# A change to a kernel

A Trainium2 kernel in Tile. Each change is traced through the code before it is run; then its result is given, and at the end why.

## The inputs

From the reference program:

~~~python
D_MODEL = 1024
BATCH = 1
SEQ = 256
DEPTH = 2
WINDOWS = (128, 512, 2048)
DILATIONS = (1, 4, 16)
N_GROUPS = 3
HEADS_PER_GROUP = 8
HEAD_DIM = 128
N_ATTN_HEADS = N_GROUPS * HEADS_PER_GROUP
ATTN_OUT_WIDTH = HEADS_PER_GROUP * HEAD_DIM
QKV_WIDTH = N_GROUPS * 3 * HEADS_PER_GROUP * HEAD_DIM
NUM_BUCKETS = 32
MAX_DISTANCE = 2048
LRU_WIDTH = D_MODEL
LRU_BLOCKS = 4
LRU_BLOCK_WIDTH = LRU_WIDTH // LRU_BLOCKS
LRU_CONV_WIDTH = 4
LRU_C = 8.0
D_FF = 3 * D_MODEL
FFN_CONV_WIDTH = 3
RMS_EPS = 1e-6
NEG_INF = -1e30
N_ATTN_LAYERS = (DEPTH + 1) // 2
N_LRU_LAYERS = DEPTH // 2
DEPTH_2 = 1
CTX_LEN = 256
GRID_W = 64
N_HEADS_GDN = 4
N_HEADS_RET = 4
W_GDN = N_HEADS_GDN * HEAD_DIM
W_RET = N_HEADS_RET * HEAD_DIM
MIX_WIDTH = W_GDN + W_RET
IN_COLS = 4 * W_GDN + 4 * N_HEADS_GDN + 4 * W_RET
CONV_K = 5
CHUNK = 64
D_FF_2 = ((8 * D_MODEL + 3 * 256 - 1) // (3 * 256)) * 256
ROPE_THETA = 10000.0
ROPE_SEQ_PAIRS = 16
ROPE_ROW_PAIRS = 24
ROPE_COL_PAIRS = 24
NORM_EPS = 1e-6
def setup_inputs(seed=0):
    out = dict(first_inputs(seed))
    for name, value in second_inputs(seed + 1).items():
        if name != "x":
            out[name + "_2"] = value
    return out
def setup_inputs(seed=0):
    import zlib
    import numpy as np
    out = dict(_drawn_inputs(seed))
    spreads = {}
    factors = {'lru_ga_b': 8.0,
     'lru_gx_b': 8.0,
     'ada_b_2': 3.05,
     'norm_mix_g_2': 3.425,
     'norm_ffn_g_2': 3.069,
     'gdn_a_log_2': 3.271,
     'gdn_norm_g_2': 8.0,
     'ret_norm_g_2': 6.952}
    for name, (base, spread) in spreads.items():
        noise = np.random.default_rng([zlib.crc32(name.encode()), seed]).standard_normal(out[name].shape)
        drawn = base * np.exp(spread * noise) if base else spread * noise
        out[name] = jnp.asarray(drawn.astype(out[name].dtype))
    for name, factor in factors.items():
        out[name] = (out[name] * factor).astype(out[name].dtype)
    return out
~~~

## The kernel

This version passes the check below. Parts that the changes do not touch are left out, as marked.

~~~python
from contextlib import ExitStack
import numpy as np
import concourse.bass as bass
# ... lines 4 to 9 stand in the diff
PSUM = bass.MemoryType.PSUM
DRAM = bass.MemoryType.DRAM
SEQ = 256
KT = 8
HEADS = 8
NH = 4
# ... lines 16 to 21 left out
SX = 32.0
# ... lines 23 to 27 left out
QSCALE = 128 ** -0.5
TS = (slice(0, 128), slice(128, 256))
# ... lines 30 to 45 left out
class K:
    def __init__(self, tc, ctx, d):
# ... lines 48 to 51 left out
        self.wf = pool("wf", 5)
        self.ws = pool("ws", 10)
        self.act = pool("act", 1)
        self.row = pool("row", 2)
        self.ps = pool("ps", 1, space=PSUM)
# ... lines 57 to 60 left out
        nc.sync.dma_start(self.vec, d["vec"])
        self.ident = self.const.tile([128, 128], F32, name="ident")
        nc.sync.dma_start(self.ident, d["ident"])
        self.one = self.const.tile([128, 1], F32, name="one")
# ... lines 65 to 73 stand in the diff
        while self.credit[name] > 0 and q:
            try:
                self.credit[name] -= next(q[0])
            except StopIteration:
                q.pop(0)
    def v(self, name, i=0, n=None):
        o, m = VEC[name]
        return self.vec[:, o + i:o + i + (m - i if n is None else n)]
    def split(self, hi, lo, src, scale):
        nc = self.nc
        nc.scalar.activation(hi, src, AF.Copy, scale=scale)
        nc.vector.scalar_tensor_tensor(lo, src, scale, hi, op0=ALU.mult, op1=ALU.subtract)
# ... lines 86 to 89 left out
            f = self.wf.tile([128, CH], F32, name="wf")
            nc.sync.dma_start(f, src[:, c:c + CH])
            hi = self.ws.tile([128, CH], F16, name="wh")
# ... lines 93 to 97 left out
        f = self.wf.tile([128, CH], F32, name="wf")
# ... lines 99 to 102 left out
        (sh, sl), (mh, ml) = st, mv
        nc.tensor.matmul(acc, sh, mh, start=start, stop=False, skip_group_check=True)
        nc.tensor.matmul(acc, sh, ml, start=False, stop=False, skip_group_check=True)
        nc.tensor.matmul(acc, sl, mh, start=False, stop=stop, skip_group_check=True)
    def mm(self, acc, st, mv, start=True, stop=True):
        self.nc.tensor.matmul(acc, st, mv, start=start, stop=stop, skip_group_check=True)
    def tile_fm(self, acc, chunk, h, start=True):
# ... lines 110 to 112 left out
    def spread(self, col, out=None):
        n = col.shape[-1]
        bc = self.ps.tile([128, n, 128], F32, name="stat") if out is None else out
# ... lines 116 to 118 left out
    def rstd(self, st, n):
        nc = self.nc
        m = st.shape[-1]
        s = self.row.tile([128, 8], F32, name="std")
        nc.scalar.activation(s[:, :m], st, AF.Sqrt, scale=1.0 / n, bias=self.eps)
        r = self.row.tile([128, 8], F32, name="rstd")
        nc.vector.reciprocal(r[:, :m], s[:, :m])
        return r[:, :m]
    def sumsq(self, src, scale=1.0):
# ... lines 128 to 134 stand in the diff
            yield st
    def pre_norm(self, gain, shift=None, src=None, dst=None):
        nc = self.nc
        src = self.x if src is None else src
        for st in self.sumsq(src if callable(src) else lambda k: src[:, k]):
            pass
        r = self.spread(self.rstd(st, 1024))
        if dst is None:
            dst = self.act.tile([128, 2, KT, SEQ], F16, name="h")
        hh, hl = dst[:, 0], dst[:, 1]
        for k in range(KT):
            t = self.row.tile([128, SEQ], F32, name="hn", bufs=3)
# ... lines 147 to 151 left out
    def lazy_norm(self, gain, shift=None):
        nc = self.nc
        h = self.act.tile([128, 2, KT, SEQ], F16, name="h")
        gs = self.row.tile([128, KT], F32, name="gs")
        nc.vector.tensor_scalar(gs, gain, SX, None, op0=ALU.mult)
# ... lines 157 to 165 left out
    def accs(self):
        return [self.ps.tile([128, 2, SEQ], F32, name=f"acc{i}") for i in range(4)]
    def post_norm(self, accs, gain, scale):
        nc = self.nc
        gs = self.row.tile([128, KT], F32, name="gs")
        nc.vector.tensor_scalar(gs, gain, scale, None, op0=ALU.mult)
# ... lines 172 to 182 left out
    def project_out(self, accs, src, mv, order=range(KT), fill=None):
# ... lines 184 to 192 left out
    def attention(self):
        nc, tc, d = self.nc, self.tc, self.d
        with ExitStack() as ctx:
            sb = ctx.enter_context(tc.tile_pool(name="at", bufs=2))
            one = ctx.enter_context(tc.tile_pool(name="at1", bufs=1))
            dr = ctx.enter_context(tc.tile_pool(name="atd", bufs=1, space=DRAM))
# ... lines 199 to 227 left out
    def bias_table(self, one, dr):
# ... lines 229 to 234 left out
        rows = dr.tile([24, 384], F32, name="rows")
# ... lines 236 to 242 left out
    def head_bias(self, sb, rows, h):
        tab = sb.tile([128, 3, 256], F32, name="tab")
        src = bass.AP(tensor=rows.tensor, offset=rows.offset + h * 384, ap=[[1, 128], [8 * 384, 3], [1, 256]])
# ... lines 246 to 248 left out
    def head(self, h, s, sb, hx, tab, vv, oh, ol):
# ... lines 250 to 264 left out
        sc = QSCALE / (SX * SX)
        a = slice(None)
        p0 = self.ps.tile([128, 3, 128], F32, name="acc0")
        for g in range(3):
            self.mm3(p0[:, g], pair(q, a, g, TS[0]), pair(k, a, g, TS[0]), g == 0, g == 2)
        nc.vector.scalar_tensor_tensor(lg0, p0, sc, rev(0, 3, 128), op0=ALU.mult, op1=ALU.add)
# ... lines 271 to 274 left out
        p2 = self.ps.tile([128, 256], F32, name="acc2")
# ... lines 276 to 278 left out
        for i, lg in enumerate((lg0, lg1)):
# ... lines 280 to 294 left out
        po = self.ps.tile([128, SEQ], F32, name="acc3")
# ... lines 296 to 300 left out
    def ffn(self, nff, src, h, evac, sp, accs, fill=0.0, tail=4):
# ... lines 302 to 320 left out
    def conv_ffn(self, layer):
        nc, tc, d = self.nc, self.tc, self.d
        with ExitStack() as ctx:
            sb = ctx.enter_context(tc.tile_pool(name="ff", bufs=2))
# ... lines 325 to 331 left out
            def evac(j, u):
                gv = sb.tile([128, 2, SEQ], F32, name="gv")
# ... lines 334 to 336 left out
                for s in range(2):
                    w = s * 24 + j
                    nc.scalar.activation(gv[:, s], u[:, s], AF.Identity, scale=cw[:, 2, w:w + 1],
                                         bias=cb[:, w:w + 1])
# ... lines 341 to 343 left out
                ge = sb.tile([128, SEQ], F32, name="ge")
# ... lines 345 to 368 left out
    def lru(self):
        nc, tc, d = self.nc, self.tc, self.d
        with ExitStack() as ctx:
            sb = ctx.enter_context(tc.tile_pool(name="lr", bufs=2))
            one = ctx.enter_context(tc.tile_pool(name="lr1", bufs=1))
# ... lines 374 to 387 left out
            ge = one.tile([128, KT, SEQ], F32, name="lge")
# ... lines 389 to 404 left out
            for half in range(2):
                us, qs = [], []
                for m in range(half * 4, half * 4 + 4):
# ... lines 408 to 413 left out
                    for w in range(2):
# ... lines 415 to 419 left out
                        nc.scalar.activation(t, acc, AF.Tanh, scale=0.5, bias=hb[:, w * 8 + m:w * 8 + m + 1])
                        th.append(t)
                    u = sb.tile([128, SEQ], F32, name="lu", bufs=4)
                    nc.scalar.activation(u, th[0], AF.Tanh, scale=m2[:, m:m + 1], bias=m2[:, m:m + 1])
                    nc.vector.scalar_tensor_tensor(hs[:, m], th[1], 1.0, xb[:, m], op0=ALU.add, op1=ALU.mult)
                    rc = sb.tile([128, SEQ], F32, name="rc")
                    nc.vector.tensor_scalar(rc, u, 1.0, None, op0=ALU.add)
                    nc.vector.reciprocal(rc, rc)
# ... lines 428 to 435 stand in the diff
                    u, q = us[i], qs[i]
                    nc.scalar.activation(q, q, AF.Sqrt)
                    nc.vector.tensor_tensor(q, q, hs[:, m], op=ALU.mult)
                    nc.vector.tensor_tensor_scan(hs[:, m], u, q, 0.0, op0=ALU.mult, op1=ALU.add)
                    nc.vector.tensor_tensor(hs[:, m], hs[:, m], ge[:, m], op=ALU.mult)
# ... lines 441 to 452 left out
        raw = self.wf.tile([128, CH], F32, name="wf")
        nc.sync.dma_start(raw, self.d[name].to_broadcast([128, CH]))
        cs = pool.tile([128, CH], F32, name="s" + name)
        nc.scalar.activation(cs, raw, AF.Tanh, scale=0.5)
        nc.vector.scalar_tensor_tensor(cs, cs, 1.0, raw, op0=ALU.add, op1=ALU.mult)
        return cs
    def ada_blocks(self, blocks, pairs, pool):
        nc = self.nc
        junk = pool.tile([128, CH], F16, name="junk", bufs=1)
        for b in blocks:
            w = self.wf.tile([128, CH], F32, name="wf")
# ... lines 464 to 467 left out
            yield float(len(pairs))
        s = slice(blocks[0], blocks[-1] + 1)
        for _, dst in pairs:
            nc.vector.tensor_tensor(dst[:, s], dst[:, s], self.v("adab", blocks[0], len(blocks)), op=ALU.add)
    def setup2(self):
        nc, d, c = self.nc, self.d, self.const
        self.mod = c.tile([128, 48], F32, name="mod")
# ... lines 475 to 487 stand in the diff
        nc.vector.tensor_scalar(self.cw2, self.v("cw2").rearrange("p (a b) -> p a b", a=5), INV, None, op0=ALU.mult)
        self.coef = c.tile([128, 8], F32, name="coef")
        nc.scalar.activation(self.coef, self.v("alog"), AF.Exp)
        nc.vector.tensor_scalar(self.coef[:, 0:4], self.coef[:, 0:4], -1.0, None, op0=ALU.mult)
        self.lg = c.tile([128, 8], F32, name="lg")
        lp = self.log1p_exp(self.v("rdl"), 8)
        nc.vector.tensor_scalar(self.lg, self.v("rdl"), 0.0, None, op0=ALU.min)
        nc.vector.tensor_tensor(self.lg, self.lg, lp, op=ALU.subtract)
        self.S = c.tile([128, 8, 128], F32, name="S")
        self.R = c.tile([128, 2, NH, 128], F32, name="R")
    def group(self, name):
        src = self.d["w_in"][["q", "k", "v", "z", "rq", "rk", "rv", "rg"].index(name)]
        return self.weights(src[:, 0:2 * CH]) + self.weights(src[:, 2 * CH:])
# ... lines 501 to 508 stand in the diff
            o = (k % 2) * 512 + i * 128
            self.mm3(acc, pair(chunks[k // 2], slice(None), slice(o, o + 128)), pair(h, slice(None), k),
                     k == 0, k == KT - 1)
        return acc
    def group_tm(self, chunks, h, t):
        acc = self.bank([128, 512])
# ... lines 515 to 519 left out
    def conv_group(self, name, gi, h, norm, extra=1.0):
        nc = self.nc
        dst = self.s1.tile([128, NH, SEQ], F32, name="gk" if name == "k" else "gv")
        chunks = self.group(name)
        for i in range(NH):
            acc = self.group_fm(chunks, h, i)
            w = gi * 4 + i
            o = dst[:, i]
            nc.scalar.activation(o, acc, AF.Copy, scale=self.cw2[:, 2, w:w + 1])
            for s, j in ((slice(2, 256), slice(0, 254)), (slice(1, 256), slice(0, 255)),
                         (slice(0, 255), slice(1, 256)), (slice(0, 254), slice(2, 256))):
                tap = 2 + j.start - s.start
                nc.vector.scalar_tensor_tensor(o[:, s], acc[:, j], self.cw2[:, tap, w:w + 1], o[:, s],
                                               op0=ALU.mult, op1=ALU.add)
            th = self.row.tile([128, SEQ], F32, name="th")
            nc.scalar.activation(th, o, AF.Tanh, scale=0.5)
            nc.vector.scalar_tensor_tensor(o, th, 1.0, o, op0=ALU.add, op1=ALU.mult)
            yield 2.7
# ... lines 538 to 544 stand in the diff
            r = self.rstd(st, 4)
            yield 1.8
            for i in range(0, NH, 2):
                bc = self.spread(r[:, i * 2:i * 2 + 4], self.up.tile([128, 4, 128], F32, name="u"))
                nc.vector.scalar_tensor_tensor(dst[:, i:i + 2], dst[:, i:i + 2], 0.5 * extra,
                                               bc.rearrange("p (a b) -> p a b", a=2), op0=ALU.mult, op1=ALU.mult)
                yield 1.0
        return dst
    def token_major(self, src, name, scale=1.0):
        nc = self.nc
        dst = self.s2.tile([128, 2, NH, 128], F32, name="t" + name)
# ... lines 556 to 562 left out
    def gates(self, h):
# ... lines 564 to 572 left out
        beta = self.s1.tile([128, 2, 8], F32, name="beta")
        nc.scalar.activation(beta, p[:, :, 8:16], AF.Tanh, scale=0.5 * INV)
        nc.vector.tensor_scalar(beta, beta, 0.5, 0.5, op0=ALU.mult, op1=ALU.add)
        yield 1.6
        lp = self.log1p_exp(xa.rearrange("p a b -> p (a b)"), 16)
        gs = self.s1.tile([128, 2, 8], F32, name="gs")
        nc.vector.scalar_tensor_tensor(gs.rearrange("p a b -> p (a b)"), xa.rearrange("p a b -> p (a b)"), 0.0, lp,
                                       op0=ALU.max, op1=ALU.add)
        for t in range(2):
# ... lines 582 to 709 stand in the diff
            for dd in range(2):
                t = step if dd == 0 else 1 - step
                c = t * 2 + dd
                el, ek, sc = sm[:, c, 1, 4:8], sm[:, c, 2, 0:4], sm[:, c, 2, 4:8]
                S = self.S[:, dd * 4:dd * 4 + 4]
                zero = not lat and step == 0
                be = beta[:, t, dd * 4:dd * 4 + 4]
# ... lines 717 to 723 stand in the diff
                        self.mm(p[:, i], k[:, i, TS[t]], S[:, i], i == 0, True)
                    z = self.tmp()
                    for i in range(NH):
# ... lines 727 to 752 stand in the diff
                    if zero:
                        nc.scalar.activation(S, p, AF.Copy)
                    else:
# ... lines 756 to 762 stand in the diff
        pos = self.s0.tile([128, 2, 2], F32, name="rpos")
        nc.sync.dma_start(pos, self.d["rpos"])
        ch = self.group("rk")
# ... lines 766 to 773 left out
            a = self.s0.tile([128, NH, 128], F32, name="e1")
# ... lines 775 to 786 left out
        for dd in range(2):
            p = self.up.tile([128, NH, 128], F32, name="u")
            for t in range(2):
                e = self.s0.tile([128, 4], F32, name="rz")
                nc.vector.tensor_scalar(e, self.lg[:, dd * 4:dd * 4 + 4], pos[:, dd, t:t + 1], None, op0=ALU.mult)
                nc.scalar.activation(e, e, AF.Exp)
                kz = self.s0.tile([128, NH, 128], F32, name="z")
                nc.vector.tensor_tensor(kz, rk[:, t], b3(e), op=ALU.mult)
                for i in range(NH):
                    self.mm(p[:, i], kz[:, i], rv[:, t, i], t == 0 and i == 0, t == 1)
                yield 1.0
# ... lines 798 to 814 stand in the diff
        ch = self.group(name)
        dst = side.tile([128, NH, SEQ], F32, name="l" + name)
        if not hasattr(self, "ropel"):
            self.ropel = side.tile([128, 2, SEQ], F32, name="ropel")
            nc.sync.dma_start(self.ropel, self.d["rope_lat"])
        for i in range(NH):
            acc = self.group_fm(ch, h, i)
            sw = self.row.tile([128, SEQ], F32, name="hn", bufs=3)
            nc.scalar.activation(sw[0:64], acc[64:128], AF.Copy, scale=INV * scale)
            nc.scalar.activation(sw[64:128], acc[0:64], AF.Copy, scale=INV * scale)
            nc.vector.scalar_tensor_tensor(dst[:, i], acc, INV * scale, self.ropel[:, 0], op0=ALU.mult, op1=ALU.mult)
            nc.vector.tensor_tensor(sw, sw, self.ropel[:, 1], op=ALU.mult)
            nc.vector.tensor_tensor(dst[:, i], dst[:, i], sw, op=ALU.add)
            yield 2.7
        return dst
# ... lines 830 to 836 stand in the diff
            nc.vector.scalar_tensor_tensor(dst[:, i], dst[:, i], 1.0, acc, op0=ALU.add, op1=ALU.mult)
            yield 2.7
        return dst
    def retention(self, h, ys):
        nc, side = self.nc, self.s3
        rq = yield from self.rope_fm("rq", h, 1.0)
        rk = yield from self.rope_fm("rk", h, QSCALE)
        ch = self.group("rv")
        rv = side.tile([128, 2, NH, 128], F32, name="rv")
        for t in range(2):
            acc = self.group_tm(ch, h, t)
# ... lines 848 to 854 stand in the diff
                self.mm(s[:, t], rk[:, i, TS[t]], rq[:, i], t == 0, True)
            pt = self.tmq().rearrange("p (t a) b -> p t (a b)", t=2)
            nc.vector.tensor_tensor(pt[:, 0], s[:, 0], self.decay[:, i, 128:384], op=ALU.mult)
            nc.vector.tensor_tensor(pt[:, 1], s[:, 1], self.decay[:, i, 0:256], op=ALU.mult)
            o = self.bank([128, SEQ])
# ... lines 860 to 879 stand in the diff
            nc.vector.scalar_tensor_tensor(oc[:, i], oc[:, i], self.hg[:, 1:2], sg[:, i], op0=ALU.mult, op1=ALU.mult)
            yield 0.9
        self.finish(st, oc, ys, 4)
        yield 2.0
    def finish(self, st, oc, ys, base):
# ... lines 885 to 891 left out
    def gdn_out(self, sz, ys):
        nc, side = self.nc, self.s3
        st = self.ps.tile([128, 8], F32, name="stat")
        oc = self.s2.tile([128, NH, SEQ], F32, name="y")
        for t in range(2):
            sq = self.tmp().rearrange("p a b -> p (a b)")
            nc.scalar.activation(sq, self.o[t].rearrange("p a b -> p (a b)"), AF.Square)
            for i in range(NH):
                c = i * 2 + t
                self.mm(st[:, c:c + 1], sq[:, i * 128:i * 128 + 128], self.one, t == 0 and i == 0, True)
            nc.vector.scalar_tensor_tensor(oc[:, :, TS[t]], self.o[t], self.hg[:, 0:1], sz[:, :, TS[t]],
                                           op0=ALU.mult, op1=ALU.mult)
        self.finish(st, oc, ys, 0)
    def lat_mod(self, shift, scale, gain, dst):
        nc = self.nc
        nc.vector.scalar_tensor_tensor(dst, scale, 1.0, gain, op0=ALU.add, op1=ALU.mult)
        return dst, shift
    def ctx_norm(self):
        nc = self.nc
        gs, sh = self.lat_mod(self.cmod[:, 0:8], self.cmod[:, 8:16], self.v("nmg"), self.cgs)
        hc = self.s1.tile([128, 2, KT, SEQ], F16, name="hc")
        def src(k):
# ... lines 914 to 916 left out
        self.pre_norm(gs, sh, src=src, dst=hc)
        self.hc = (hc[:, 0], hc[:, 1])
        yield 4.0
    def ctx_early(self):
        h = self.hc
        self.cb = yield from self.gates(h)
# ... lines 923 to 928 stand in the diff
                next(gen)
            except StopIteration as e:
                return e.value
    def first_block(self, todo):
        tc = self.tc
        if self.second:
            self.s1 = self.ctx.enter_context(tc.tile_pool(name="s1", bufs=1))
# ... lines 936 to 947 left out
        if self.second:
            self.s2 = self.ctx2.enter_context(tc.tile_pool(name="s2", bufs=1))
# ... lines 950 to 952 left out
        self.fill(1e9)
    def block2(self):
        nc, tc, d = self.nc, self.tc, self.d
        self.s3 = self.ctx2.enter_context(tc.tile_pool(name="s3", bufs=1))
        tables = self.ret_tables()
        gs, sh = self.lat_mod(self.mod[:, 0:8], self.mod[:, 8:16], self.v("nmg"), self.cgs)
# ... lines 959 to 975 stand in the diff
        self.gate_add(accs, self.mod[:, 16:24], INV)
        self.ctx2.close()
        with ExitStack() as ctx:
            sb = ctx.enter_context(tc.tile_pool(name="f2", bufs=2))
            self.ffp = ctx.enter_context(tc.tile_pool(name="f2p", bufs=6))
            gs, sh = self.lat_mod(self.mod[:, 24:32], self.mod[:, 32:40], self.v("nfg"), self.cgs)
            h = self.pre_norm(gs, sh)
# ... lines 983 to 999 left out
    def gate_add(self, accs, gate, scale):
        nc = self.nc
        gs = self.row.tile([128, KT], F32, name="gs")
        nc.vector.tensor_scalar(gs, gate, scale, None, op0=ALU.mult)
        for m in range(KT):
            nc.vector.scalar_tensor_tensor(self.x[:, m], accs[m // 2][:, m % 2], gs[:, m:m + 1], self.x[:, m],
                                           op0=ALU.mult, op1=ALU.add)
# ... lines 1007 to 1016 stand in the diff
    if k.second:
        k.setup2()
    k.first_block(todo)
    if k.second:
        k.block2()
    k.store(out)
def t5_bucket(dist):
    max_exact = 16
    dd = np.maximum(dist, 1).astype(np.float64)
# ... lines 1026 to 1035 left out
def constants():
# ... lines 1037 to 1039 left out
    for g in range(3):
        for u in range(384):
            dist = u - 127
            if dist >= 0 and dist % DILATIONS[g] == 0 and dist <= WINDOWS[g]:
                hot[t5_bucket(np.array(dist)), g, u] = 1.0
            else:
                hot[32, g, u] = -1e30
# ... lines 1047 to 1059 stand in the diff
    c["rope_lat"] = np.stack([np.concatenate([cos, cos], 1).T, np.concatenate([-sin, sin], 1).T], axis=1)
    cos, sin = rope_angles(i, np.zeros(256), np.zeros(256))
    t = np.stack([np.concatenate([cos, cos], 1), np.concatenate([sin, sin], 1)], axis=1)
# ... lines 1063 to 1069 stand in the diff
    return np.ascontiguousarray(np.asarray(a).reshape(-1, n, 128).transpose(2, 0, 1).reshape(128, -1))
def ktiles(w):
    k, n = w.shape
    return w.reshape(k // 128, 128, n).transpose(1, 0, 2)
def layout(i):
    i = {k: np.asarray(v) for k, v in i.items()}
    d = constants()
    d["x"] = ktiles(i["x"][0].T)
    d["ctx"] = ktiles(i["ctx_2"][0].T)
# ... lines 1079 to 1094 left out
    blocks = np.empty((4, 6, 128, 3072), np.float32)
# ... lines 1096 to 1132 left out
~~~

## The check

Each version is built for the chip and then run in the instruction-level simulator with its race detector on. The run must end, and the outputs must be finite and agree with the reference within bounds. A version can fail by a data race, a semaphore race, a deadlock, NaN or inf, wrong values, a read of memory that it has not written, or a refusal by the build. The simulator fills memory that was never written with NaN and refuses most reads of bytes that still belong to an earlier tile. Tile gives a tile its slot at its first write; tiles of one tag take their slots in the order in which the code first writes them, while other ready work may be reordered; a deadlock over slots is found when the kernel is built. The race detector takes semaphore waits and drains, with what follows from them, as order. Queue order serves between TensorE's matmuls and transposes, except in the row-tile case below; on another engine it does not order a compute instruction's write after an earlier compute instruction's read, whatever the distance. It also counts as data races, when nothing orders them, two engines on one PSUM bank and 32-partition quadrant, reads included; two matmuls from different row tiles of one tiling mode into one bank and quadrant; and two Pool instructions in which different Q7 cores both read or both write the same 16 partitions, the cores being counted from each operand's start partition. A wait on an engine's compute instruction covers its earlier compute instructions. Most reads of SBUF or PSUM bytes last written under another tensor's name are refused, padding included.

## Change 1, to the kernel above

~~~diff
--- before.py
+++ after.py
@@ -4,6 +4,7 @@
 from concourse import mybir
 F32 = mybir.dt.float32
 F16 = mybir.dt.float16
+BF16 = mybir.dt.bfloat16
 AF = mybir.ActivationFunctionType
 ALU = mybir.AluOpType
 AX = mybir.AxisListType
@@ -65,9 +66,9 @@
         nc.gpsimd.memset(self.one, 1.0)
         self.eps = self.const.tile([128, 1], F32, name="eps")
         nc.gpsimd.memset(self.eps, EPS)
-        self.fillers = {"main": [], "ada": []}
-        self.credit = {"main": 0.0, "ada": 0.0}
-        self.lat, self.turn = False, 0
+        self.fillers = {"main": [], "ada": [], "lat": []}
+        self.credit = {"main": 0.0, "ada": 0.0, "lat": 0.0}
+        self.lat, self.q_done, self.turn, self.gturn = False, False, 0, 0
     def fill(self, budget, name="main"):
         q = self.fillers[name]
         self.credit[name] = min(self.credit[name], 0.0) + budget
@@ -128,7 +129,7 @@
         nc = self.nc
         st = self.ps.tile([128, 2], F32, name="stat")
         for k in range(KT):
-            sq = self.row.tile([128, SEQ], F32, name="sq", bufs=4)
+            sq = self.row.tile([128, SEQ], F32, name="sq", bufs=3)
             nc.scalar.activation(sq, src(k), AF.Square, scale=scale)
             for t in range(2):
                 self.mm(st[:, t:t + 1], sq[:, TS[t]], self.one, k == 0 and t == 0, k == KT - 1)
@@ -428,8 +429,7 @@
                     q = sb.tile([128, SEQ], F32, name="lq", bufs=4)
                     nc.vector.scalar_tensor_tensor(q, u, 0.0, rc, op0=ALU.max, op1=ALU.mult)
                     nc.vector.tensor_tensor(q, q, rc, op=ALU.mult)
-                    nc.vector.tensor_scalar(u, u, -1.0, 1.0, op0=ALU.mult, op1=ALU.add)
-                    nc.vector.tensor_tensor(u, u, rc, op=ALU.mult)
+                    nc.vector.tensor_scalar(u, rc, 2.0, -1.0, op0=ALU.mult, op1=ALU.add)
                     us.append(u)
                     qs.append(q)
                 for i, m in enumerate(range(half * 4, half * 4 + 4)):
@@ -475,13 +475,19 @@
         self.cmod = c.tile([128, 16], F32, name="cmod")
         self.tri = c.tile([128, 2, 128], F32, name="tri")
         nc.sync.dma_start(self.tri, d["tri"])
-        self.masks = c.tile([128, 5, 128], F32, name="masks")
+        self.masks = c.tile([128, 4, 128], F32, name="masks")
+        self.maskb = c.tile([128, 2, 128], BF16, name="maskb")
+        self.identb = c.tile([128, 128], BF16, name="identb")
         self.cgs = c.tile([128, KT], F32, name="cgs")
         self.hg = c.tile([128, 2], F32, name="hg")
         nc.vector.tensor_scalar(self.hg, self.vec[:, VEC["gng"][0]:VEC["gng"][0] + 2], 0.5 * INV, None, op0=ALU.mult)
         nc.sync.dma_start(self.masks, d["masks"])
+        big = self.row.tile([128, SEQ], F32, name="sq", bufs=3)
+        nc.sync.dma_start(big, d["big"])
+        nc.scalar.activation(self.maskb, big.rearrange("p (a b) -> p a b", a=2), AF.Copy)
+        nc.scalar.activation(self.identb, self.ident, AF.Copy)
         self.wab = (c.tile([128, 128], F16, name="wabh"), c.tile([128, 128], F16, name="wabl"))
-        wab = self.row.tile([128, SEQ], F32, name="sq", bufs=4)[:, 0:128]
+        wab = self.row.tile([128, SEQ], F32, name="sq", bufs=3)[:, 0:128]
         nc.sync.dma_start(wab, d["w_ab"])
         self.split(self.wab[0], self.wab[1], wab, SW)
         self.cw2 = c.tile([128, 5, 12], F32, name="cw2")
@@ -501,8 +507,9 @@
     def bank(self, shape):
         if not self.lat:
             return self.up.tile(shape, F32, name="u")
-        self.turn ^= 1
-        return self.ps.tile(shape, F32, name=f"acc{2 + self.turn}")
+        self.turn += 1
+        n = self.turn % 2 + 2 if self.q_done else self.turn % 4
+        return self.ps.tile(shape, F32, name=f"acc{n}")
     def group_fm(self, chunks, h, i):
         acc = self.bank([128, SEQ])
         for k in range(KT):
@@ -538,7 +545,7 @@
         if norm:
             st = self.ps.tile([128, 8], F32, name="stat")
             for i in range(NH):
-                sq = self.row.tile([128, SEQ], F32, name="sq", bufs=4)
+                sq = self.row.tile([128, SEQ], F32, name="sq", bufs=3)
                 nc.scalar.activation(sq, dst[:, i], AF.Square)
                 for t in range(2):
                     self.mm(st[:, i * 2 + t:i * 2 + t + 1], sq[:, TS[t]], self.one, i == 0 and t == 0, True)
@@ -582,128 +589,164 @@
             nc.vector.tensor_tensor(gs[:, t], gs[:, t], self.coef, op=ALU.mult)
         return beta, gs
     def gb(self, shape=(128, NH, 128)):
-        if self.lat:
+        self.gturn += 1
+        if self.lat and self.gturn % 3:
             return self.up.tile(list(shape), F32, name="u")
         return self.ps.tile(list(shape), F32, name="g")
     def tmq(self):
         return self.s3.tile([128, NH, 128], F32, name="tmq", bufs=2)
     def tmp(self):
-        return self.s2.tile([128, NH, 128], F32, name="tmp", bufs=6)
-    def gdn(self, k, v, beta, gs, q=None):
+        return self.s2.tile([128, NH, 128], F32, name="tmp", bufs=5)
+    def scale_heads(self, dst, src, cols):
+        for i in range(NH):
+            self.nc.scalar.activation(dst[:, i], src[:, i], AF.Copy, scale=cols[:, i:i + 1])
+    def cumul(self, gs, t, dd, mask):
+        g = self.gb()
+        for i in range(NH):
+            self.mm(g[:, i], gs[:, t, dd * 4 + i:dd * 4 + i + 1].to_broadcast([128, 128]), self.tri[:, dd], i == 0, True)
+        return g, lambda: self.mm(g, self.identb, self.maskb[:, mask:mask + 1].to_broadcast([128, NH, 128]), False, True)
+    def decays(self, beta, gs):
+        nc = self.nc
+        sm = self.s2.tile([128, 4, 4, 8], F32, name="sm")
+        p = self.ps.tile([128, 4, 8], F32, name="stat")
+        for c in range(4):
+            t, dd = c // 2, c % 2
+            src = gs[:, t, dd * 4:dd * 4 + 4]
+            self.mm(p[:, c, 0:4], self.tri[:, dd], src, c == 0, True)
+            self.mm(p[:, c, 4:8], self.one.to_broadcast([128, 128]), src, False, True)
+        nc.vector.tensor_copy(sm[:, :, 0], p)
+        nc.vector.tensor_scalar(sm[:, :, 3, 0:4], sm[:, :, 0, 0:4], -1.0, None, op0=ALU.mult)
+        nc.vector.tensor_tensor(sm[:, :, 2, 0:4], sm[:, :, 0, 4:8], sm[:, :, 0, 0:4], op=ALU.subtract)
+        for dd in range(2):
+            sgn = 1.0 if dd == 0 else -1.0
+            e = lambda i, s: sm[:, dd::2, i, s]
+            nc.scalar.activation(e(2, slice(0, 4)), e(2, slice(0, 4)), AF.Exp, scale=sgn)
+            nc.scalar.activation(e(1, slice(0, 8)), e(0, slice(0, 8)), AF.Exp, scale=sgn)
+        nc.vector.tensor_scalar(sm[:, 0::2, 2, 4:8], sm[:, 0::2, 1, 0:4], -1.0, None, op0=ALU.mult)
+        nc.vector.scalar_tensor_tensor(sm[:, 1::2, 2, 4:8], sm[:, 1::2, 1, 0:4], -1.0, beta[:, :, 4:8],
+                                       op0=ALU.mult, op1=ALU.mult)
+        return sm
+    def blocks(self, ap, size, odd):
+        v = ap.rearrange("p n (g w b) -> p n g w b", w=2, b=size)
+        return v[:, :, :, odd]
+    def merge(self, u, sl, di, dt, zt, dd):
+        nc = self.nc
+        for lv, size in enumerate((16, 32, 64)):
+            last = size == 64
+            z = self.tmp() if last else zt[lv]
+            ze = self.blocks(z, size, 0)
+            p = self.gb((128, NH, 64))
+            for i in range(NH):
+                self.mm(p[:, i], u[:, sl.start + i], self.blocks(dt, size, 0)[:, i], i == 0, True)
+            mk = self.blocks(self.masks[:, 1 + lv:2 + lv], size, 0).to_broadcast([128, NH, 64 // size, size])
+            nc.vector.tensor_tensor(ze, p.rearrange("p n (g b) -> p n g b", b=size), mk, op=ALU.mult)
+            yield 1.0
+            if not last:
+                p = self.gb((128, 2, NH, 64))
+                for i in range(NH):
+                    self.mm(p[:, 0, i], di[:, i], ze[:, i], i == 0, True)
+                for i in range(NH):
+                    self.mm(p[:, 1, i], z[:, i], self.blocks(di, size, 1)[:, i], False, True)
+                for w, o in ((0, self.blocks(dt, size, 0)), (1, self.blocks(di, size, 1))):
+                    nc.vector.tensor_tensor(o, o, p[:, w].rearrange("p n (g b) -> p n g b", b=size), op=ALU.subtract)
+                yield 1.0
+                continue
+            nc.scalar.activation(u[:, sl], di if dd == 0 else dt, AF.Copy)
+            p = self.gb((128, NH, 64))
+            rows = slice(0, 64) if dd == 0 else slice(64, 128)
+            for i in range(NH):
+                if dd == 0:
+                    self.mm(p[0:64, i], z[:, i, 0:64], di[:, i, 64:128], i == 0, True)
+                else:
+                    self.mm(p[:, i], di[:, i], z[:, i, 0:64], i == 0, True)
+            o = u[rows, sl, 64:128] if dd == 0 else u[rows, sl, 0:64]
+            nc.vector.tensor_tensor(o, o, p[rows], op=ALU.subtract)
+            yield 1.0
+    def gdn(self, k, v, beta, gs, lat=False):
         nc, s2, d = self.nc, self.s2, self.d
-        lat = q is not None
         tk = yield from self.token_major(k, "k")
         tv = yield from self.token_major(v, "v", 0.5)
-        if lat:
-            q = yield from q()
-        b3 = lambda a: a.unsqueeze(2).to_broadcast([128, NH, 128])
-        m3 = lambda i: self.masks[:, i].unsqueeze(1).to_broadcast([128, NH, 128])
         u = s2.tile([128, 16, 128], F32, name="U")
         ud = s2.tile([128, 32, 32], F32, name="ud")
         nc.gpsimd.memset(ud, 0.0)
-        sm = s2.tile([128, 4, 4, 8], F32, name="sm")
+        zt = [s2.tile([128, NH, 128], F32, name=f"z{lv}") for lv in range(2)]
+        for z in zt:
+            nc.gpsimd.memset(z, 0.0)
+        sm = self.decays(beta, gs)
         if lat:
             qe = self.s3.tile([128, 4, NH, 128], F32, name="qe")
             pq = self.s3.tile([128, 4, NH, 128], F32, name="pq")
+        yield 1.0
         for t in range(2):
             kp = self.gb()
             for i in range(NH):
                 self.mm(kp[:, i], k[:, i, TS[t]], k[:, i, TS[t]], i == 0, True)
-            kk = self.tmp()
-            nc.scalar.activation(kk, kp, AF.Copy)
-            if lat:
-                kq = self.ps.tile([128, NH, 128], F32, name="g")
-                for i in range(NH):
-                    self.mm(kq[:, i], k[:, i, TS[t]], q[:, i, TS[t]], i == 0, True)
+            kb = [self.tmp(), self.tmp()]
+            for dd in range(2):
+                self.scale_heads(kb[dd], kp, beta[:, t, dd * 4:dd * 4 + 4])
             for dd in range(2):
                 c = t * 2 + dd
-                sgn = 1.0 if dd == 0 else -1.0
-                g = self.gb()
+                g, mask = self.cumul(gs, t, dd, 0)
+                if lat:
+                    nc.scalar.activation(qe[:, c], g, AF.Exp, scale=1.0 if dd == 0 else -1.0)
+                mask()
+                e1 = pq[:, c] if lat and dd == 0 else self.tmp()
                 for i in range(NH):
-                    self.mm(g[:, i], gs[:, t, dd * 4 + i:dd * 4 + i + 1].to_broadcast([128, 128]),
-                            self.tri[:, dd], i == 0, True)
-                dg = self.tmp()
-                gc = sm[:, c, 0, 0:4]
-                nc.vector.tensor_tensor(dg, g, self.ident.unsqueeze(1).to_broadcast([128, NH, 128]), op=ALU.mult)
-                nc.vector.reduce_sum(gc, dg, axis=AX.X)
-                e1 = self.tmp()
-                for i in range(NH):
-                    nc.vector.scalar_tensor_tensor(e1[:, i], g[:, i], gc[:, i:i + 1], self.masks[:, 0],
-                                                   op0=ALU.subtract, op1=ALU.add)
-                nc.scalar.activation(e1, e1, AF.Exp)
-                last = g[:, :, 127 if dd == 0 else 0]
-                eg, el, ek, sc = (sm[:, c, 1, 0:4], sm[:, c, 1, 4:8], sm[:, c, 2, 0:4], sm[:, c, 2, 4:8])
-                nc.vector.tensor_tensor(ek, last, gc, op=ALU.subtract)
-                nc.scalar.activation(ek, ek, AF.Exp, scale=sgn)
-                nc.scalar.activation(el, last, AF.Exp, scale=sgn)
-                nc.scalar.activation(eg, gc, AF.Exp, scale=sgn)
-                if dd == 0:
-                    nc.vector.tensor_scalar(sc, eg, -1.0, None, op0=ALU.mult)
-                else:
-                    nc.vector.scalar_tensor_tensor(sc, eg, -1.0, beta[:, t, 4:8], op0=ALU.mult, op1=ALU.mult)
-                for i in range(NH):
-                    nc.vector.scalar_tensor_tensor(u[:, c * 4 + i], kk[:, i], beta[:, t, dd * 4 + i:dd * 4 + i + 1],
-                                                   e1[:, i], op0=ALU.mult, op1=ALU.mult)
-                if lat:
-                    ge = self.tmp()
-                    nc.scalar.activation(ge, g, AF.Exp, scale=sgn)
-                    nc.gpsimd.tensor_tensor(qe[:, c], q[:, :, TS[t]], ge, op=ALU.mult)
-                    if dd == 1:
-                        e1 = self.tmp()
-                        for i in range(NH):
-                            nc.vector.scalar_tensor_tensor(e1[:, i], g[:, i], gc[:, i:i + 1], self.masks[:, 1],
-                                                           op0=ALU.subtract, op1=ALU.add)
-                        nc.scalar.activation(e1, e1, AF.Exp, scale=-1.0)
-                    nc.vector.tensor_tensor(pq[:, c], kq, e1, op=ALU.mult)
-                yield 2.0
-            yield 1.0
+                    nc.scalar.activation(e1[:, i], g[:, i], AF.Exp, bias=sm[:, c, 3, i:i + 1])
+                nc.vector.tensor_tensor(u[:, c * 4:c * 4 + 4], kb[dd], e1, op=ALU.mult)
+                if lat and dd == 1:
+                    g, mask = self.cumul(gs, t, dd, 1)
+                    mask()
+                    for i in range(NH):
+                        nc.scalar.activation(pq[:, c, i], g[:, i], AF.Exp, scale=-1.0, bias=sm[:, c, 0, i:i + 1])
+                yield 3.0
         for b in range(4):
             s = slice(b * 32, b * 32 + 32)
-            nc.scalar.activation(ud[s, :, 0:16], u[s, :, s].rearrange("p n f -> p f n"), AF.Copy)
+            src = u[s, :, s].rearrange("p n f -> p f n")
+            if b % 2:
+                nc.vector.tensor_copy(ud[s, :, 0:16], src)
+            else:
+                nc.scalar.activation(ud[s, :, 0:16], src, AF.Copy)
         flat = lambda a: a.rearrange("p a b -> p (a b)")
         xt = s2.tile([128, 32, 32], F32, name="xt")
         nc.vector.transpose(flat(xt), flat(ud))
         y = s2.tile([128, 32, 32], F32, name="y")
         nc.sync.dma_start(flat(y), d["eye"].to_broadcast([128, 1024]))
         yt = s2.tile([128, 32, 32], F32, name="ud")
-        for j in range(31):
-            r, n = 31 - j, j + 1
-            o = yt[:, 0:r, 0:n]
-            nc.vector.tensor_tensor(o, xt[:, j + 1:32, j:j + 1].to_broadcast([128, r, n]),
-                                    y[:, j:j + 1, 0:n].to_broadcast([128, r, n]), op=ALU.mult)
-            nc.vector.tensor_tensor(y[:, j + 1:32, 0:n], y[:, j + 1:32, 0:n], o, op=ALU.subtract)
-            if j % 8 == 7:
-                yield 0.5
+        def at(a, row, col, dims):
+            return bass.AP(tensor=a.tensor, offset=a.offset + row * 32 + col, ap=[a.ap[0], [528, 2]] + dims)
+        for j in range(15):
+            r, n = 15 - j, j + 1
+            o = at(yt, 0, 0, [[32, r], [1, n]])
+            low = at(y, j + 1, 0, [[32, r], [1, n]])
+            nc.vector.tensor_tensor(o, at(xt, j + 1, j, [[32, r], [0, n]]), at(y, j, 0, [[0, r], [1, n]]), op=ALU.mult)
+            nc.vector.tensor_tensor(low, low, o, op=ALU.subtract)
+        yield 6.0
         w = s2.tile([128, 32, 32], F32, name="xt")
         nc.vector.transpose(flat(w), flat(y))
         w2 = s2.tile([128, 32, 32], F32, name="ud")
         nc.vector.transpose(w2, y.rearrange("p a b -> p b a"))
-        yield 0.5
-        bd = self.masks[:, 4].rearrange("p (b f) -> p b f", b=4).unsqueeze(1).to_broadcast([128, NH, 4, 32])
+        bd = self.masks[:, 0].rearrange("p (b f) -> p b f", b=4).unsqueeze(1).to_broadcast([128, NH, 4, 32])
         for c in range(4):
-            dd = c % 2
             sl = slice(c * 4, c * 4 + 4)
             di, dt = self.tmp(), self.tmp()
             for o, src in ((di, w), (dt, w2)):
                 nc.vector.tensor_tensor(o.rearrange("p n (b f) -> p n b f", b=4), bd,
                                         src[:, :, sl].rearrange("p f n -> p n f").unsqueeze(2).to_broadcast([128, NH, 4, 32]),
                                         op=ALU.mult)
-            for lv in range(2):
-                z = self.tmp()
-                p = self.gb()
+            yield from self.merge(u, sl, di, dt, zt, c % 2)
+        if lat:
+            q = self.need_q()
+            for t in range(2):
+                kq = self.gb()
                 for i in range(NH):
-                    self.mm(p[:, i], u[:, c * 4 + i], dt[:, i], i == 0, True)
-                nc.vector.tensor_tensor(z, p, m3(2 + lv), op=ALU.mult)
-                yield 1.0
-                for o, left, right in ((dt, di, z), (di, z, di)):
-                    if lv == 1 and (o is di) != (dd == 0):
-                        continue
-                    p = self.gb()
-                    for i in range(NH):
-                        self.mm(p[:, i], left[:, i], right[:, i], i == 0, True)
-                    nc.vector.tensor_tensor(o if lv == 0 else u[:, sl], o, p, op=ALU.subtract)
-                    yield 1.0
-        if lat:
+                    self.mm(kq[:, i], k[:, i, TS[t]], q[:, i, TS[t]], i == 0, True)
+                for dd in range(2):
+                    c = t * 2 + dd
+                    nc.vector.tensor_tensor(pq[:, c], kq, pq[:, c], op=ALU.mult)
+                    nc.vector.tensor_tensor(qe[:, c], q[:, :, TS[t]], qe[:, c], op=ALU.mult)
+                yield 2.0
+            self.q_done = True
             self.o = [self.ps.tile([128, NH, 128], F32, name=f"acc{t}") for t in range(2)]
         first = {0: True, 1: True}
         for step in range(2):
@@ -717,7 +760,7 @@
                 base = tv[:, t]
                 if dd == 1:
                     base = self.tmp()
-                    nc.gpsimd.tensor_tensor(base, tv[:, t], b3(be), op=ALU.mult)
+                    self.scale_heads(base, tv[:, t], be)
                 if not zero:
                     p = self.gb()
                     for i in range(NH):
@@ -727,26 +770,25 @@
                         nc.vector.scalar_tensor_tensor(z[:, i], p[:, i], sc[:, i:i + 1], base[:, i],
                                                        op0=ALU.mult, op1=ALU.add)
                     base = z
-                    yield 1.0
+                    yield 2.0
                 p = self.gb()
                 for i in range(NH):
                     self.mm(p[:, i], u[:, c * 4 + i], base[:, i], i == 0, True)
                 vn = self.tmp()
                 if dd == 0:
-                    nc.vector.tensor_tensor(vn, p, b3(be), op=ALU.mult)
+                    nc.vector.tensor_tensor(vn, p, be.unsqueeze(2).to_broadcast([128, NH, 128]), op=ALU.mult)
                 else:
                     nc.scalar.activation(vn, p, AF.Copy)
-                yield 1.0
+                yield 1.5
                 if lat:
                     o = self.o[t]
                     for i in range(NH):
                         self.mm(o[:, i], S[:, i], qe[:, c, i], first[t] and i == 0, False)
                         self.mm(o[:, i], vn[:, i], pq[:, c, i], False, not first[t])
                     first[t] = False
-                    yield 2.0
                 if not (lat and step == 1):
                     kd = self.tmp()
-                    nc.gpsimd.tensor_tensor(kd, tk[:, t], b3(ek), op=ALU.mult)
+                    self.scale_heads(kd, tk[:, t], ek)
                     p = self.gb()
                     for i in range(NH):
                         self.mm(p[:, i], kd[:, i], vn[:, i], i == 0, True)
@@ -756,7 +798,7 @@
                         for i in range(NH):
                             nc.vector.scalar_tensor_tensor(S[:, i], S[:, i], el[:, i:i + 1], p[:, i],
                                                            op0=ALU.mult, op1=ALU.add)
-                    yield 1.0
+                    yield 1.5
     def ret_ctx(self, h):
         nc = self.nc
         b3 = lambda a: a.unsqueeze(2).to_broadcast([128, NH, 128])
@@ -798,17 +840,17 @@
             nc.scalar.activation(self.R[:, dd], p, AF.Copy)
     def ret_tables(self):
         nc, s3 = self.nc, self.s3
-        dist = s3.tile([128, 4, 384], F32, name="qe")
+        dist = s3.tile([128, 3, 384], F32, name="qe")
         nc.sync.dma_start(dist, self.d["dist"])
         self.rrow = s3.tile([128, 2, SEQ], F32, name="rrow")
         nc.sync.dma_start(self.rrow, self.d["rrow"])
         self.decay = s3.tile([128, NH, 384], F32, name="decay")
         for i in range(NH):
-            e = [self.tmq().rearrange("p a b -> p (a b)")[:, 0:384] for _ in range(2)]
-            for dd in range(2):
-                nc.scalar.activation(e[dd], dist[:, dd], AF.Exp, scale=self.lg[:, dd * 4 + i:dd * 4 + i + 1])
-                nc.gpsimd.tensor_tensor(e[dd], e[dd], dist[:, 2 + dd], op=ALU.mult)
-            nc.gpsimd.tensor_tensor(self.decay[:, i], e[0], e[1], op=ALU.add)
+            e = self.tmq().rearrange("p a b -> p (a b)")[:, 0:384]
+            nc.scalar.activation(e, dist[:, 0], AF.Copy, scale=self.lg[:, i:i + 1])
+            nc.vector.scalar_tensor_tensor(e, dist[:, 1], self.lg[:, 4 + i:5 + i], e, op0=ALU.mult, op1=ALU.add)
+            nc.scalar.activation(e, e, AF.Exp)
+            nc.vector.tensor_tensor(self.decay[:, i], e, dist[:, 2], op=ALU.add)
             yield 0.1
     def rope_fm(self, name, h, scale):
         nc, side = self.nc, self.s3
@@ -830,7 +872,7 @@
     def silu_group(self, name, h):
         nc = self.nc
         ch = self.group(name)
-        dst = self.s3.tile([128, NH, SEQ], F32, name="srg" if name == "rg" else "lrk")
+        dst = self.s3.tile([128, NH, SEQ], F32, name="srg") if name == "rg" else self.s1.tile([128, NH, SEQ], F32, name="gv")
         for i in range(NH):
             acc = self.group_fm(ch, h, i)
             nc.scalar.activation(dst[:, i], acc, AF.Tanh, scale=0.5 * INV)
@@ -848,7 +890,7 @@
             nc.scalar.activation(rv[:, t], acc, AF.Copy, scale=INV)
             yield 5.2
         sg = yield from self.silu_group("rg", h)
-        oc = self.s2.tile([128, NH, SEQ], F32, name="xt")
+        oc = rq
         for i in range(NH):
             s = self.bank([128, 2, SEQ])
             for t in range(2):
@@ -860,20 +902,18 @@
             for dd in range(2):
                 qx = self.row.tile([128, SEQ], F32, name="hn", bufs=3)
                 nc.scalar.activation(qx, self.rrow[:, dd], AF.Exp, scale=self.lg[:, dd * 4 + i:dd * 4 + i + 1])
-                nc.gpsimd.tensor_tensor(qx, qx, rq[:, i], op=ALU.mult)
+                nc.vector.tensor_tensor(qx, qx, rq[:, i], op=ALU.mult)
                 self.mm(o, self.R[:, dd, i], qx, dd == 0, False)
             for t in range(2):
                 self.mm(o, rv[:, t, i], pt[:, t], False, t == 1)
             nc.scalar.activation(oc[:, i], o, AF.Copy)
             yield 2.6
-        mean = side.tile([128, 128], F32, name="mean")
-        nc.gpsimd.memset(mean, 1.0 / 128)
         st = self.ps.tile([128, 8], F32, name="stat")
         for i in range(NH):
             p = self.bank([128, SEQ])
-            self.mm(p, mean, oc[:, i])
-            nc.vector.tensor_tensor(oc[:, i], oc[:, i], p, op=ALU.subtract)
-            sq = self.row.tile([128, SEQ], F32, name="sq", bufs=4)
+            self.mm(p, self.one.to_broadcast([128, 128]), oc[:, i])
+            nc.vector.scalar_tensor_tensor(oc[:, i], p, -1.0 / 128, oc[:, i], op0=ALU.mult, op1=ALU.add)
+            sq = self.row.tile([128, SEQ], F32, name="sq", bufs=3)
             nc.scalar.activation(sq, oc[:, i], AF.Square)
             for t in range(2):
                 self.mm(st[:, i * 2 + t:i * 2 + t + 1], sq[:, TS[t]], self.one, i == 0 and t == 0, True)
@@ -923,6 +963,10 @@
         self.ck = yield from self.conv_group("k", 1, h, True)
         yield from self.ret_ctx(h)
         self.cv = yield from self.conv_group("v", 2, h, False)
+    def need_q(self):
+        while self.q is None:
+            self.fill(1.0, "lat")
+        return self.q
     def run(self, gen):
         while True:
             try:
@@ -959,17 +1003,27 @@
         h = self.pre_norm(gs, sh)
         yt = self.s1.tile([128, 2, KT, SEQ], F16, name="hc")
         ys = (yt[:, 0], yt[:, 1])
+        self.lat = True
         beta, gv = self.run(self.gates(h))
         k = self.run(self.conv_group("k", 1, h, True))
         v = self.run(self.conv_group("v", 2, h, False))
         self.run(tables)
-        self.lat = True
-        g = self.gdn(k, v, beta, gv, q=lambda: self.conv_group("q", 0, h, True, QSCALE))
-        self.run(g)
-        r = self.retention(h, ys)
-        self.run(r)
-        sz = self.run(self.silu_group("z", h))
-        self.gdn_out(sz, ys)
+        self.q = None
+        def others():
+            self.q = yield from self.conv_group("q", 0, h, True, QSCALE)
+            yield from self.retention(h, ys)
+        def z():
+            self.sz = yield from self.silu_group("z", h)
+        self.fillers["lat"] += [others()]
+        for cost in self.gdn(k, v, beta, gv, lat=True):
+            if self.q_done and self.fillers["lat"] and len(self.fillers["lat"]) == 1 and not self.zq:
+                self.fillers["lat"].append(z())
+                self.zq = True
+            self.fill(self.wrate * cost, "lat")
+        if not self.zq:
+            self.fillers["lat"].append(z())
+        self.fill(1e9, "lat")
+        self.gdn_out(self.sz, ys)
         self.lat = False
         accs = self.accs()
         self.project_out(accs, d["w_o2"], lambda k: (ys[0][:, k], ys[1][:, k]), order=(4, 5, 6, 7, 0, 1, 2, 3))
@@ -1007,10 +1061,10 @@
     def store(self, out):
         self.nc.sync.dma_start(out, self.x)
 ORDER = ("attn", "ffn0", "lru", "ffn1", "all")
-def body(tc, ctx, d, out, stop="all", start=None, rate=2.0, gap=11.0):
+def body(tc, ctx, d, out, stop="all", start=None, rate=3.0, gap=11.0, wrate=1.2):
     k = K(tc, ctx, d)
     k.ctx = ctx
-    k.rate, k.gap = rate, gap
+    k.rate, k.gap, k.wrate, k.zq = rate, gap, wrate, False
     todo = ORDER[ORDER.index(start) + 1 if start else 0:ORDER.index(stop) + 1]
     k.second = "all" in todo
     k.ctx2 = ctx.enter_context(ExitStack())
@@ -1047,13 +1101,11 @@
     c["hot"] = hot
     p, f = np.arange(128)[:, None], np.arange(128)[None, :]
     c["tri"] = np.stack([p <= f, p >= f], axis=1).astype(np.float32)
-    masks = np.zeros((128, 5, 128), np.float32)
-    masks[:, 0] = np.where(f >= p, 0.0, -1e30)
-    masks[:, 1] = np.where(p >= f, 0.0, 1e30)
-    masks[:, 2] = (p // 32 % 2 == 1) & (f // 32 == p // 32 - 1)
-    masks[:, 3] = (p >= 64) & (f < 64)
-    masks[:, 4] = p // 32 == f // 32
-    c["masks"] = masks
+    c["big"] = np.concatenate([np.where(f >= p, 0.0, -1e30), np.where(p >= f, 0.0, 1e30)], axis=1)
+    masks = [p // 32 == f // 32]
+    for n in (16, 32, 64):
+        masks.append((p // n % 2 == 1) & (f // n == p // n - 1))
+    c["masks"] = np.stack(masks, axis=1)
     c["eye"] = np.eye(32, dtype=np.float32).reshape(1, 1024)
     i = np.arange(256)
     cos, sin = rope_angles(np.full(256, 256.0), i // 64, i % 64)
@@ -1063,7 +1115,7 @@
     c["rope_ctx"] = t.reshape(2, 128, 2, 128).transpose(1, 0, 2, 3)
     c["rpos"] = np.stack([255 - i, i]).reshape(2, 2, 128).transpose(2, 0, 1)
     dist = np.arange(384)[None, :] - np.arange(128)[:, None] - 128
-    c["dist"] = np.stack([np.maximum(dist, 0), np.maximum(-dist, 0), dist >= 0, dist <= 0], axis=1)
+    c["dist"] = np.stack([np.maximum(dist, 0), np.maximum(-dist, 0), dist == 0], axis=1)
     c["rrow"] = np.broadcast_to(np.stack([i + 1, 256 - i])[None], (128, 2, 256))
     return c
 def cols(a, n):
~~~

### Trace

1. The hunks in order.
 - BF16 name; a "lat" filler; `q_done` and `gturn`.
 - Tag "sq" goes from 4 to 3 slots.
 - LRU: `u` becomes `2*rc - 1`.
 - `setup2`: masks shrink to 4; `maskb`, `identb` and a "sq" tile `big` are new.
 - `bank`: lat mode rotates acc0..acc3, then acc2/acc3 once `q_done`.
 - `gb`: mixes tags "u" and "g". "tmp" goes from 6 to 5.
 - `cumul`, `decays`, `blocks` and `merge` are new; `gdn` is rebuilt with 16-wide base blocks and three merge levels.
 - `ret_tables`: three planes of `dist`.
 - `silu_group`: z goes to the s1 tag "gv". Retention: `oc = rq`, and `self.one` gives the mean.
 - `block2`: the rest of the branch interleaves through "lat"; the rate changes.
 - Host constants: `big`, `masks`, `dist`.

2. LRU. The old value is (1-u)*rc with rc = 1/(1+u), which equals 2*rc-1. `q` reads `u` in the lines above, before the overwrite. The algebra holds.

3. Setup constants. `big` is [128,256], written by DMA and read as [128,2,128] into `maskb`. `identb` is copied from `self.ident`. Both stay in `const` and have a writer before any read. `np.stack(masks, axis=1)` gives (128,4,128), matching the tile. It is boolean; the old `dist` and `rpos` were integer arrays loaded into F32 tiles, so a cast stands in the omitted layout lines. The "sq" tag holds two live tiles at most in setup (`big`, `wab`), and both are consumed at once.

4. `decays`. `self.mm(p[:, c, 0:4], self.tri[:, dd], src, c == 0, True)` yields the cumulative sum per token, the old diagonal `gc`. `self.one.to_broadcast` as stationary gives the total, the old `last`. Only c=0 clears the bank's bits, so columns 4:8 and c=1..3 find clear bits and overwrite. Slots: plane 0 gc and total; plane 1 eg and el; plane 2 ek and sc; plane 3 0:4 is -gc. Plane 3 4:8 is never written; is it read? The uses are `sm[:, c, 3, i:i + 1]` with i to 3, so no. For dd=1, `sm[:, 1::2, 2, 4:8]` takes c=1,3 against `beta[:, :, 4:8]`, t=0,1. The shapes agree at [128,2,4].

5. `cumul` and the mask. Four fp32 matmuls fill one 2 KiB bank, i=0 clearing. `mask()` then adds identb^T @ maskb with start False; the bits are set, so it accumulates. In lat mode the ScalarE read of `g` for `qe` comes between these; Tile orders the later matmul write after that read. exp(g - gc - 1e30) is 0 and finite. For dd=1, `scale=-1.0, bias=sm[:, c, 0, ...]` on +1e30 gives exp(gc - g - 1e30), also 0. The signs match the old expressions. bf16 holds 1e30 approximately, which suffices.

6. Base solve. `at` has free dims [528,2], [32,r], [1,n]; 528 = 16*32+16 is the second diagonal block. j=0: r=15, n=1, rows 1..15 minus x[.,0]*y[0,0]. j=7: r=8, n=8, rows 8..15. j=14: r=1, n=15, row 15. The highest element is 528+15*32+14=1022, inside 1024. Three free dims fit the VectorE layout of three 3-D patterns that the Trainium skill gives. `yt` is read only where the preceding multiply wrote it. Off-diagonal 16-blocks keep the zeros of `eye`. Closed.

7. `merge`, size 16. z wants rows in odd blocks and columns in even ones; mask 1 is exactly that. `zt` was zeroed whole by Pool, so the odd columns read by `z[:, i]` as stationary are zero and written. p as (128,2,NH,64) is 512 fp32, one bank; the first matmul clears it, the other seven overwrite. dt's even columns lose di^T z, and di's odd columns lose z^T di; both products are formed before either update. Size 32 repeats with g=2.
 Size 64: z comes from `tmp()` and only columns 0:64 are written. Are others read? Both branches use `z[:, i, 0:64]`. dd=0 writes p[0:64] and reads `p[rows]` with rows 0:64; the update lands at u[0:64, sl, 64:128]. dd=1 writes all of p and reads rows 64:128 into columns 0:64. Each agrees with the nonzero block of the old final product. `u[:, sl]` is overwritten after the matmuls that read it, under a tracked dependence.
 Output [128,64] against moving [128,g,size] has equal counts; what the builder asks of matching dimensionality is not printed.

8. "tmp" at 5. Per t: two `kb`, then an `e1` each: at most four live. Merge: di, dt, z. Scan: base, z, vn, kd. None needs a sixth before an earlier one is released. SBUF: z0 and z1 add 4 KiB, one tmp slot removes 2 KiB, "sq" 1 KiB and `mean` 0.5 KiB; growth is small.

9. Interleaving on tag "gv". q's `conv_group` takes "gv", still v's slot. The "lat" filler may run at yields inside `token_major(k)`, before `token_major(v)` in code order. Is that a cycle? q's first write waits for v's release, which waits for the transposes of v. Those need `tv` in s2 and a PSUM tile. q's blocked heads hold only acc banks, while the `gb` tags "u" and "g" are free; q's `spread` on "u" comes only after four heads costing 2.7 each. Which PSUM tag `token_major` uses stands in omitted lines. With `gb`, v's reads can run ahead and the slot frees. On the printed lines no cycle shows. z also takes "gv", but is appended only once `q_done`, after every read of q.

10. acc tags. Before `q_done` the filler uses acc0..acc3, each bank consumed before its yield. `self.o` takes acc0 and acc1 after `self.q_done = True`, and from then `n` is 2 or 3. `need_q` loops until `self.q` is set, and the filler still holds `others()` at that point, so it ends. `gdn_out` runs after `fill(1e9, "lat")`, with `self.sz` set on either route.

11. "stat" and "sq". `decays` reads its bank into `sm` without a yield, holding neither "g" nor "u". Three "sq" slots in `conv_group` rotate as matmuls drain. Where the main layers call the filler is partly omitted, so the effect of rate 3.0 cannot be followed further.

12. Retention. `oc[:, i]` overwrites `rq[:, i]` after both uses for that head. Ones^T oc scaled by -1/128 plus oc is the centring. `ret_tables`: at dist 0, exp(0)+1=2, as before; elsewhere one exponent is zero. Pool work is replaced by VectorE and ScalarE.

13. Weighing. Arithmetic, indices and initialised bytes agree everywhere they could be followed. The riskiest new access is q's write into "gv" before v's transposes; the separate `gb` tags appear to close it, with slot deadlock the main remaining risk. The forecast is a pass.

Verdict before the run: it passes the check (chance of passing: 70 in 100).

### Result

The version passed the check.

## Why change 1 passed

A near version deadlocked:

~~~text
DeadlockException: Deadlock detected!
Tile qe_12367 (needed by I-12368, InstDMACopy from kernel.py::844) is waiting for a slot of tag 'qe' (without tag= or offset=, a tile's tag is its name) of pool 's3' (bufs=1); all of that tag's slots are held by qe_12133.
Tile wh_13655 (needed by I-13657, InstActivation from kernel.py::85) is waiting for a slot of tag 'wh' (without tag= or offset=, a tile's tag is its name) of pool 'ws' (bufs=10); all of that tag's slots are held by wh_13408, wh_13414, wh_13420, wh_13426, wh_13619, wh_13625, wh_13631, wh_13637, wh_13643, wh_13649.
[cut]
~~~

From that version to this one:

~~~diff
--- before.py
+++ after.py
@@ -841,5 +841,5 @@
     def ret_tables(self):
         nc, s3 = self.nc, self.s3
-        dist = s3.tile([128, 4, 384], F32, name="qe")
+        dist = s3.tile([128, 3, 384], F32, name="qe")
         nc.sync.dma_start(dist, self.d["dist"])
         self.rrow = s3.tile([128, 2, SEQ], F32, name="rrow")
@@ -847,9 +847,9 @@
         self.decay = s3.tile([128, NH, 384], F32, name="decay")
         for i in range(NH):
-            e = [self.tmq().rearrange("p a b -> p (a b)")[:, 0:384] for _ in range(2)]
-            for dd in range(2):
-                nc.scalar.activation(e[dd], dist[:, dd], AF.Exp, scale=self.lg[:, dd * 4 + i:dd * 4 + i + 1])
-                nc.gpsimd.tensor_tensor(e[dd], e[dd], dist[:, 2 + dd], op=ALU.mult)
-            nc.gpsimd.tensor_tensor(self.decay[:, i], e[0], e[1], op=ALU.add)
+            e = self.tmq().rearrange("p a b -> p (a b)")[:, 0:384]
+            nc.scalar.activation(e, dist[:, 0], AF.Copy, scale=self.lg[:, i:i + 1])
+            nc.vector.scalar_tensor_tensor(e, dist[:, 1], self.lg[:, 4 + i:5 + i], e, op0=ALU.mult, op1=ALU.add)
+            nc.scalar.activation(e, e, AF.Exp)
+            nc.vector.tensor_tensor(self.decay[:, i], e, dist[:, 2], op=ALU.add)
             yield 0.1
     def rope_fm(self, name, h, scale):
@@ -1008,8 +1008,8 @@
         k = self.run(self.conv_group("k", 1, h, True))
         v = self.run(self.conv_group("v", 2, h, False))
+        self.run(tables)
         self.q = None
         def others():
             self.q = yield from self.conv_group("q", 0, h, True, QSCALE)
-            yield from tables
             yield from self.retention(h, ys)
         def z():
@@ -1116,5 +1116,5 @@
     c["rpos"] = np.stack([255 - i, i]).reshape(2, 2, 128).transpose(2, 0, 1)
     dist = np.arange(384)[None, :] - np.arange(128)[:, None] - 128
-    c["dist"] = np.stack([np.maximum(dist, 0), np.maximum(-dist, 0), dist >= 0, dist <= 0], axis=1)
+    c["dist"] = np.stack([np.maximum(dist, 0), np.maximum(-dist, 0), dist == 0], axis=1)
     c["rrow"] = np.broadcast_to(np.stack([i + 1, 256 - i])[None], (128, 2, 256))
     return c
~~~

The easiest place to break was tag "qe" of pool `s3`, one slot, shared by `dist` in `ret_tables` and by `qe` in `gdn`. `self.run(tables)` stands before `gdn` starts, so `dist` is written first. All its readers fill `self.decay` and need nothing from `gdn`; then the slot frees.

The near version had `yield from tables` inside `others()`, after q. The message shows the reversed order: the DMA into `qe_12367` (I-12368) waits while `qe_12133`, likely `gdn`'s, holds the slot. That tile is last read in the scan, by `self.mm(o[:, i], S[:, i], qe[:, c, i], ...)`. The scan comes after the filler's table code.

Likely closing of the cycle: retention's output accumulator `o` for head 0 sits in acc0 until `self.decay` exists, while `self.o` needs acc0 and acc1 before the scan can release `qe`. The ten held `wh` slots would be weights queued behind it. The message is cut, so this chain is not pinned.

The deciding rule is Tile's slot order, seen in the message: one tag's tiles take slots in code order of first write, and a tile that waits for a holder whose readers wait on it deadlocks. The changed `dist` planes only alter the arithmetic. The near version yields no program.

On a chip. No chip run of this version is shown, and a pass in the simulator leaves that open.

The trace in hindsight. The forecast was right. Steps 9 and 10 decided it, testing "gv" and the acc banks for cycles, yet no step tested tag "qe" or the place of `self.run(tables)`, the risk the near version fell to; of the tables, step 12 checked only the arithmetic. Steps 3, 7, 9 and 11 leaned partly on left-out or unprinted matters: the boolean cast, matching operand dimensionality, `token_major`'s PSUM tag, and where fillers are called. The pass settles these for the build and the simulator, along with the space that step 8 did not total.

To carry over. When generators are interleaved through a filler, list every bufs=1 tag that both sides write, and check that the first holder's last reader needs nothing issued behind the second tile's first write.
